# A change to a kernel

A Trainium2 kernel in raw Bass. Each change is traced through the code before it is run; then its result is given, and at the end why.

## The inputs

From the reference program:

~~~python
D_MODEL = 1024
BATCH = 1
SEQ = 256
DEPTH = 2
D_CONV_A = 512
CONV_A_WIDTH = 3
D_CONV_B = 512
CONV_B_WIDTH = 31
N_HEADS = 16
HEAD_DIM = 64
D_ATTN = N_HEADS * HEAD_DIM
BLOCK_Q = 128
N_GROUPS = 4
EXPERTS_PER_GROUP = 8
N_EXPERTS = N_GROUPS * EXPERTS_PER_GROUP
TOP_K = 2
D_EXPERT = 512
ROW_CHUNK = 256
LN_EPS = 1e-5
DEEPNORM_ALPHA = (2 * DEPTH) ** 0.25
DEEPNORM_BETA = (8 * DEPTH) ** -0.25
N_EVEN = (DEPTH + 1) // 2
N_ODD = DEPTH // 2
D_IN_EVEN = 3 * D_CONV_A + 2 * D_CONV_B
D_MIX_EVEN = D_CONV_A + D_CONV_B
RMS_EPS = 1e-6
ROPE_THETA = 500000.0
SSD_HEAD_DIM = 64
SSD_D_INNER = D_MODEL
SSD_HEADS = SSD_D_INNER // SSD_HEAD_DIM
SSD_GROUPS = 4
SSD_D_STATE = 128
SSD_CONV = 4
SSD_CHUNK = 256
SSD_CONV_DIM = SSD_D_INNER + 2 * SSD_GROUPS * SSD_D_STATE
DIL_PAIRS = ((128, 1), (512, 4), (2048, 16))
DIL_HEAD_DIM = 64
DIL_HEADS_PER_GROUP = 8
DIL_HEADS = DIL_HEADS_PER_GROUP * len(DIL_PAIRS)
DIL_QKV = DIL_HEADS * DIL_HEAD_DIM
MOBA_HEAD_DIM = 64
def setup_inputs(seed=0):
    out = dict(first_inputs(seed))
    for name, value in second_inputs(seed + 1).items():
        if name != "x":
            out[name + "_2"] = value
    return out
def setup_inputs(seed=0):
    import zlib
    import numpy as np
    out = dict(_drawn_inputs(seed))
    spreads = {}
    factors = {'even_conv_b_bias': 3.97,
     'even_norm_b_b': 7.411,
     'router_group_b': 8.0,
     'router_expert_b': 6.291,
     'even_conv_b_2': 6.188,
     'even_q_norm_2': 8.0,
     'even_k_norm_2': 8.0,
     'odd_norm_w_2': 5.751,
     'odd_q_norm_2': 8.0,
     'odd_k_norm_2': 8.0}
    for name, (base, spread) in spreads.items():
        noise = np.random.default_rng([zlib.crc32(name.encode()), seed]).standard_normal(out[name].shape)
        drawn = base * np.exp(spread * noise) if base else spread * noise
        out[name] = jnp.asarray(drawn.astype(out[name].dtype))
    for name, factor in factors.items():
        out[name] = (out[name] * factor).astype(out[name].dtype)
    return out
~~~

## The kernel

This version passes the check below. Parts that the changes do not touch are left out, as marked.

~~~python
from contextlib import ExitStack
import numpy as np
import concourse.bass as bass
from concourse import mybir
F32 = mybir.dt.float32
I32 = mybir.dt.int32
ALU = mybir.AluOpType
ACT = mybir.ActivationFunctionType
AX = mybir.AxisListType.X
P = 128
TOK = 256
D = 1024
KT = D // P
# ... lines 14 to 17 left out
QUAD = 4
QUADS = EXPERTS // QUAD
# ... lines 20 to 25 left out
QUAD_CHUNKS = 3 * QUAD
# ... lines 27 to 49 left out
CONV, MOE0, STICK, MOE1, SSD, MOBA = range(6)
# ... lines 51 to 55 left out
    at, out = 0, {}
# ... lines 57 to 77 left out
def constants(c):
    r = np.arange(P)
    row, col = r[:, None], r[None, :]
    def put(name, value, at=0):
# ... lines 82 to 84 left out
    put("ident", row == col)
# ... lines 86 to 113 left out
def build(nc, a, out, first=0, last=5):
    on = range(first, last + 1)
    turns = [n for n in TURNS if int({"x": n[1:], "h": n[1:], "q": "4" if n in
             ("qk0", "qk1", "qk2") else "5"}[n[0]]) in on]
    turn = {n: k for k, n in enumerate(turns)}
    base, at = {}, 0
# ... lines 120 to 122 left out
    in_ring = [g for g in range(at) if not any(g - base[n] in EXTRA for n in (MOE0, MOE1)
# ... lines 124 to 129 left out
    place_of, loads_of, before_in = {}, {}, {}
    held, loaded = {}, [0] * RING
    for g in in_ring:
        n, from_ = seq[g], seq[g] if g < late else seq[late]
        b = (from_ + (n - from_) % LATE_RING) % RING
# ... lines 135 to 142 stand in the diff
    ctx = ExitStack()
    with ctx:
        def sb(name, words, dt=F32):
            return ctx.enter_context(nc.sbuf_tensor(name, [P, words], dt))
        sems = {}
        def sem(name):
            if name not in sems:
                sems[name] = ctx.enter_context(nc.semaphore(name))
            return sems[name]
# ... lines 152 to 158 left out
        ps = ctx.enter_context(nc.psum_tensor("ps", [P, 8, 512], F32))
        def bank(b):
            return ps[:, b, :]
        def C(name):
            return con[:, CONST[name][0]:CONST[name][1]]
        class Region:
            def __init__(self, at=0, whole=None, size=ARENA):
                self.at, self.whole, self.size = at, arena if whole is None else whole, size
# ... lines 167 to 171 left out
        ident, ones = C("ident"), C("ones")
        x = x_w[:, :].rearrange("p (t c) -> p t c", t=2)
        xT = xT_w.rearrange("p (k t) -> p k t", k=KT)
        lnr = ln_w.rearrange("p (r c) -> p r c", r=2)
# ... lines 176 to 181 left out
        mv = sm(4, "p (t s) -> p t s", t=2)
        rstd = sm(2, "p (t s) -> p t s", t=2)
# ... lines 184 to 211 left out
        moved_T = sem("moved_T")
        x_ready = [sem(f"x_ready{t}") for t in range(2)]
# ... lines 214 to 218 left out
        def wait_x(eng, stage, tiles=(0, 1)):
            for t in tiles:
# ... lines 221 to 224 left out
                else:
                    eng.wait_ge(x_ready[t], stage - first)
# ... lines 227 to 239 left out
            def run(self, ins):
                self.add(ins)
                self.settle()
        r = Region()
        cv_mixT = r(KT * TOK, "p (k t) -> p k t", k=KT)
# ... lines 245 to 357 left out
        def layer_no(stage):
            return sum(s in on for s in (MOE0, MOE1) if s <= stage)
# ... lines 360 to 375 left out
        def _(sp):
# ... lines 377 to 379 left out
            def load(g, src):
                if before_in[g] is not None:
                    sp.wait_ge(chunk_done, before_in[g] + 1)
                sp.dma_start(slots[slot(g)], src).then_inc(w_in[slot(g)], 16)
# ... lines 384 to 387 left out
            def experts(stage, layer):
# ... lines 389 to 394 left out
                for j in order:
                    if j == QUAD_CHUNKS - 1:
                        g, src = b0 + j, expert_chunk(layer, 0, j)
                        sp.wait_ge(sem("half_done"), half_no(stage, "first"))
# ... lines 399 to 417 left out
                    elif j == SPARE:
                        sp.wait_ge(sem("logits"), layer_no(stage))
# ... lines 420 to 424 left out
                src = expert_chunk(layer, 1, QUAD_CHUNKS - 1)
# ... lines 426 to 430 left out
                with sp.Fori(2, QUADS) as i:
                    for j in range(QUAD_CHUNKS):
                        b = slot(b0 + QUAD_CHUNKS + j)
                        sp.wait_ge(chunk_done, i * QUAD_CHUNKS + (b0 + j - RING + 1))
                        src = expert_chunk(layer, i, j)
# ... lines 436 to 440 left out
                        else:
                            sp.dma_start(slots[b], src).then_inc(w_in[b], 16)
# ... lines 443 to 483 left out
            sp.wait_ge(x_ready[0], len(on))
            sp.dma_start(out_v[:, 0, :], x[:, 0, :]).then_inc(sem("out_stored"), 16)
            if MOBA in on:
                sp.wait_ge(sem("x_half"), 2 * sum(n < SSD for n in on) + 1)
            else:
                sp.wait_ge(x_ready[1], len(on))
            sp.dma_start(out_v[:, 1, 0:512], x[:, 1, 0:512]).then_inc(sem("out_stored"), 16)
            sp.wait_ge(x_ready[1], len(on))
# ... lines 492 to 494 left out
        def _(pool):
            step = Steps(pool, "pool_step")
            def rotate(grp, gains):
                mul = ALU.mult
                for w in range(2):
# ... lines 500 to 520 left out
                    part = rope_words(grp)
                    for n, (a_, f) in enumerate(((x1, cos), (x2, sin), (x2, cos), (x1, sin))):
                        step.add(pool.tensor_tensor(part[:, n], a_, f, mul))
                    step.settle()
                    step.add(pool.tensor_tensor(x1, part[:, 0], part[:, 1], ALU.subtract))
                    step.add(pool.tensor_tensor(x2, part[:, 2], part[:, 3], ALU.add))
                    step.settle()
                    pool.sem_inc(sem("at_qk"), 1)
            pool.wait_ge(const_in, 32)
            for n, stage in enumerate(on):
                if stage in (CONV, STICK):
                    if n:
                        for t in range(2):
                            pool.wait_ge(x_ready[t], n)
                    for k, v in enumerate((a["ln_mix_g"], a["ln_mix_b"])):
                        pool.dma_start(lnr[:, k, :], v[stage // 2:stage // 2 + 1, :]
                                       .broadcast_to([P, D])).then_inc(ln_in, 16)
                gains = C("qk4") if stage == SSD else C("qk5")
                if stage == SSD:
                    if first < SSD:
                        pool.wait_ge(sem("late_in"), 16 * ((first == CONV) + (first < STICK) + 1))
                    rotate(0, gains)
                    rotate(1, gains)
                    rotate(2, gains)
                if stage == MOBA:
                    rotate(g_no(3), gains)
# ... lines 547 to 560 stand in the diff
            def normed(stage):
                def ready(t, kk):
                    if kk == 0 and stage != first:
                        pe.wait_ge(sem("x_half"), 2 * (stage - first - 1) + t + 1)
                    elif stage != first or kk == 0:
                        wait_x(pe, stage, (t,))
                return ready
            def channels(g, b0):
                arrive(pe, g)
                w = slot8[slot(g)]
                for m in range(4):
                    o = ps[:, b0 + m // 2, (m % 2) * TOK:(m % 2 + 1) * TOK]
                    for k in range(KT):
                        ins = pe.matmul(o, w[:, k, m * P:(m + 1) * P], xT[:, k, :],
                                        start=(k == 0), stop=(k == KT - 1))
                ins.then_inc(chunk_done, 1)
            def tokens(g, b0):
                arrive(pe, g)
                w = slot8[slot(g)]
                for t in range(2):
                    for k in range(KT):
                        ins = pe.matmul(bank(b0 + t), xT[:, k, t * P:(t + 1) * P], w[:, k, :],
                                        start=(k == 0), stop=(k == KT - 1))
                ins.then_inc(chunk_done, 1)
            def keep_warm(n):
                for _ in range(n):
                    pe.matmul(ps[:, 5, 0:TOK], ident, con[:, 0:TOK], start=True, stop=True,
                              skip_group_check=True)
            def residual(t, n):
                pe.matmul(bank(2 * t + n), C("alpha"), x[:, t, n * 512:(n + 1) * 512],
                          start=True, stop=False, skip_group_check=True)
            def output_tile(g0, n_chunks, mixT, c, t, parts=(0, 1), ks=range(4)):
                if t == 0:
                    arrive(pe, g0 + c)
                w = slot4[slot(g0 + c)]
                for n in parts:
                    for k in ks:
                        ins = pe.matmul(bank(2 * t + n), mixT[:, 4 * c + k, t * P:(t + 1) * P],
                                        w[:, k, n * 512:(n + 1) * 512],
                                        start=(c == 0 and k == 0),
                                        stop=(c == n_chunks - 1 and k == 3),
                                        skip_group_check=True)
                if t == 1 and n == 1:
                    ins.then_inc(chunk_done, 1)
                elif t == 0 and c == n_chunks - 1:
                    ins.then_inc(tile_out, 1)
                return ins
            def output(g0, n_chunks, mixT, first_chunk=0, before=lambda c, t: None):
                for c in range(first_chunk, n_chunks):
                    for t in range(2):
                        before(c, t)
                        output_tile(g0, n_chunks, mixT, c, t)
            def conv_mixers():
                g = base[CONV]
                pe.wait_ge(sem("padded"), 1)
                for _ in range(4):
                    pe.matmul(ps[:, 7, 0:TOK], xT[:, 0, 0:P], xT[:, 0, :], start=True, stop=True,
                              skip_group_check=True)
                transposes("x0", x, lambda t, kk: wait_x(pe, CONV, (t,)))
# ... lines 620 to 622 left out
                for k0, k1 in PIECES:
                    if k0:
                        pe.wait_ge(sem("piece_in" if k1 < KT else "late_in"), 16)
                    for m in range(4):
                        for k in range(k0, k1):
                            ins = pe.matmul(ps[:, m, 0:TOK], w[:, k, m * P:(m + 1) * P],
                                            xT[:, k, :], start=(k == 0), stop=(k == KT - 1),
# ... lines 630 to 645 left out
                output_tile(g + 5, 2, cv_mixT, 0, 0, parts=(0,), ks=(0, 1))
                pe.wait_ge(sem("cv_stages"), 4)
                output_tile(g + 5, 2, cv_mixT, 0, 0, parts=(0,), ks=(2, 3))
                pe.wait_ge(sem("cv_centred"), 1)
                for m in range(4):
                    ins = pe.matmul(ps[:, 7, 0:TOK], C("mean"), cv_sq[:, m, :],
                                    start=(m == 0), stop=(m == 3))
                ins.then_inc(sem("cv_summed"), 1)
# ... lines 654 to 661 stand in the diff
                    ins = pe.matmul(ps[:, 4 + 2 * which + j // 2, (j % 2) * TOK:(j % 2 + 1) * TOK],
                                    ident[0:16, r:r + 1].broadcast_to([16, P]),
                                    C("ln_ffn")[0:16, :], start=True, stop=True)
                return ins
            def moe_round(tag, rnd, chunk, arrived, peeled, place, closing=None, counted=None):
# ... lines 667 to 685 left out
                def quad(i, chunk_at, opening=False, closing=None):
                    def spin(b, n=SPINS):
                        if not opening:
                            for _ in range(n):
                                pe.matmul(ps[:, b, 0:TOK], ident, x[:, 0, 0:TOK],
                                          start=True, stop=True, skip_group_check=True)
                    def up(e):
                        if e >= 2:
                            pe.wait_ge(s("hidden_turned"), i * QUAD + (n2 * QUAD + e - 1))
                        for half in range(2):
# ... lines 696 to 702 left out
                            arrived(pe, i, j)
                            w = chunk_at(j)
                            for k in range(4):
# ... lines 706 to 716 left out
                                if opening and j == 0 and k == 1:
                                    ins.then_inc(sem("half_done"), 1)
# ... lines 719 to 723 left out
                    def turn_hidden(e):
                        pe.wait_ge(s("hidden"), i * QUAD + (n2 * QUAD + e + 1))
                        pe.transpose(ps[:, 4 + e % 2, 0:P], hid[:, e % 2, :],
                                     ident).then_inc(s("turning"), 1)
# ... lines 728 to 754 left out
                    for k in range(4):
                        arrived(pe, i, 2 * QUAD + k)
                        w = chunk_at(2 * QUAD + k)
                        for n in range(2):
# ... lines 759 to 769 left out
                            if closing and k == 3 and n == 0:
                                ins.then_inc(sem("half_done"), 1)
# ... lines 772 to 804 left out
            def experts(stage, layer):
                no, name = layer_no(stage), f"x{stage}"
                rw = C("router_w").rearrange("p (l k n) -> p l k n", l=2, k=KT)
                def router(t):
                    for k in range(KT):
                        if t == 0 and k % 4 == 0:
                            wait_T(name, 1 + k // 4)
                        elif k == 0:
                            pe.wait_ge(sem("router_fed"), no)
                        elif k == 4:
                            wait_T(name)
                        ins = pe.matmul(ps[:, 6, t * 36:(t + 1) * 36],
                                        xT[:, k, t * P:(t + 1) * P], rw[:, layer, k, :],
# ... lines 818 to 820 left out
                transposes(name, x, normed(stage), (0,))
                for t in range(2):
                    pe.matmul(ps[:, 6, t * 36:(t + 1) * 36], ones[32:33, :],
                              con[32:33, rb:rb + 36], start=(t == 0), stop=False,
                              skip_group_check=True)
# ... lines 826 to 832 stand in the diff
                residual(1, 0)
                residual(1, 1)
                for _ in range(FRONT_SPINS):
                    pe.matmul(ps[:, 7, 0:TOK], ident, con[:, 0:TOK], start=True, stop=True,
                              skip_group_check=True)
# ... lines 838 to 846 left out
                def arrived(eng, i, j):
                    opening = isinstance(i, int) and i == 0
                    if j == TAIL:
                        eng.wait_ge(sem("m_tail_in"), i * 16 + (16 * QUADS * layer + 16))
                    elif not opening:
                        g = b0 + QUAD_CHUNKS + j
                        eng.wait_ge(w_in[slot(g)], i * (16 * QUAD_CHUNKS // RING)
                                    + 16 * (seq[g] // RING + 1 - QUAD_CHUNKS // RING))
                    elif j in EXTRA:
                        if j == EXTRA[0]:
                            eng.wait_ge(sem("m_extra_in"), 16 * (len(EXTRA) - 1) * (layer + 1))
                        elif j == SPARE:
                            eng.wait_ge(sem("m_spare_in"), 16 * (layer + 1))
                    else:
                        arrive(eng, b0 + j)
# ... lines 862 to 866 left out
                def closing(which):
                    if which == 0 or stage != MOE0 or not turned_raw:
                        norm_rows(layer, which).then_inc(sem("ln_rows"), 1)
                moe_round("m", layer, chunk_done, arrived,
# ... lines 871 to 873 left out
                keep_warm(7 if stage == MOE0 else 9)
# ... lines 875 to 877 left out
                with nc.body(f"pe_more_{layer}", valid_engines=[pe.engine]):
                    pe.sem_inc(sem(f"m{layer}_more_chunk"), 1)
# ... lines 880 to 891 left out
            def stick_breaking():
                g = base[STICK]
                def ready(t, kk):
                    if kk:
                        pe.wait_ge(sem("norm_act"), raw_roots + 3 + t)
                    else:
                        pe.wait_ge(sem("x_half"), 2 * (STICK - first - 1) + t + 1)
                transposes("x2", x, ready if turned_raw else normed(STICK))
# ... lines 900 to 902 left out
                def quarter(c, q):
# ... lines 904 to 907 left out
                    if c < 5:
                        for k in range(KT):
                            ins = pe.matmul(ps[:, 6 + q // 2, (q % 2) * TOK:(q % 2 + 1) * TOK],
                                            w[:, k, q * P:(q + 1) * P], xT[:, k, :],
                                            start=(k == 0), stop=(k == KT - 1))
                    else:
                        t = q // 2
                        for k in range(4 * (q % 2), 4 * (q % 2) + 4):
                            ins = pe.matmul(bank(6 + t), xT[:, k, t * P:(t + 1) * P], w[:, k, :],
# ... lines 917 to 923 stand in the diff
                    elif k == 4:
                        pe.wait_ge(sem("residual_in"), (2 if CONV in on else 0) + 2 - t)
# ... lines 926 to 932 stand in the diff
                    if k == 3 and t == 1:
                        ins.then_inc(sem("half_done"), 1)
                    return ins
                def z(pr):
                    if pr:
# ... lines 938 to 948 left out
                def later(pr):
                    if pr == 0 and first < STICK:
                        pe.wait_ge(sem("late_in"), 16 * ((first == CONV) + 1))
# ... lines 952 to 983 left out
                wait_x(pe, STICK)
# ... lines 985 to 988 left out
                for t in range(2):
                    for k in range(KT):
                        ins = pe.matmul(bank(4 + t), xT[:, k, t * P:(t + 1) * P], w[:, k, :],
# ... lines 992 to 1035 left out
                mix(6)
                out(1, 4)
                later(7)
                out(0, 4)
                out(0, 5)
                out(0, 6)
# ... lines 1042 to 1048 stand in the diff
            def half(kind, g, part, b, ks=range(KT)):
                if part == 0 and ks[0] == 0:
                    if b in holder:
                        pe.wait_ge(sem("at_proj"), holder[b])
                    projected[0] += 1
                    holder[b] = projected[0]
                    arrive(pe, g)
                w = slot8[slot(g)]
                if kind == "gate":
                    ms = (2 * part, 2 * part + 1)
                    if len(ks) < KT:
                        ms = ms[0:1] if ks[0] == 0 else ms[1:]
                    for m in ms:
                        for k in range(KT):
                            ins = pe.matmul(ps[:, b + part, (m % 2) * TOK:(m % 2 + 1) * TOK],
                                            w[:, k, m * P:(m + 1) * P], xT[:, k, :],
                                            start=(k == 0), stop=(k == KT - 1))
                else:
                    for k in ks:
                        ins = pe.matmul(bank(b + part), xT[:, k, part * P:(part + 1) * P],
                                        w[:, k, :], start=(k == 0), stop=(k == KT - 1))
                if part == 1 and ks[-1] == KT - 1:
                    ins.then_inc(chunk_done, 1)
            def seven(g, n):
# ... lines 1073 to 1089 left out
                x1, x2 = xT[:, :, 0:P], xT[:, :, P:TOK]
# ... lines 1091 to 1113 left out
            def attention(grp, ahead, extra=None, opening=False, fills=None, turned=None):
                taken_up = projected[0]
                def ready(t, kk):
# ... lines 1117 to 1120 left out
                parts = [(g, n) for kind, g in ahead if kind != "gate" for n in range(7)]
                begun = []
# ... lines 1123 to 1200 left out
            def ssd_dilated():
                g = base[SSD]
                def ready(t, kk):
                    pe.wait_ge(sem(f"h_ready{t}"), kk + 1)
# ... lines 1205 to 1212 left out
                if first < SSD:
                    pe.wait_ge(sem("late_in"), 16 * ((first == CONV) + (first < STICK) + 1))
# ... lines 1215 to 1295 left out
                parts = [(g + 6 + c, n) for c in range(3) for n in range(7)]
# ... lines 1297 to 1332 left out
            def block_attention():
                g = base[MOBA]
                def ready(t, kk):
                    pe.wait_ge(sem(f"h_ready{t}"), (2 if SSD in on else 0) + kk + 1)
# ... lines 1337 to 1373 left out
                output_tile(g + 8, 2, mixT12, 1, 1, parts=(0,)).then_inc(tile_out, 1)
# ... lines 1375 to 1382 left out
        def _(act):
# ... lines 1384 to 1389 left out
            def move_T(name, dst, scale=1.0, banks=None, order=range(4), moved=moved_T,
                       at=range(4)):
                for b in banks or (0, 1):
                    act.wait_ge(transposed, 4 * turn[name] + order.index(b) + 1)
                    kk = b % 2
                    act.activation(dst[:, 4 * kk:4 * kk + 4, (b // 2) * P:(b // 2 + 1) * P],
                                   bank(at[b]).rearrange("p (k c) -> p k c", k=4), ACT.Copy,
                                   scale=scale).then_inc(moved, 1)
# ... lines 1398 to 1407 left out
            def conv_mixers():
                g = base[CONV]
                move_T("x0", xT, banks=(0, 2))
                for c in range(2):
                    done(g + c)
                    src = bank(6).rearrange("p (m t) -> p m t", m=2) if c else ps[:, 0:2, 0:TOK]
# ... lines 1414 to 1424 left out
                act.activation(cv_a.rearrange("p (b m) t -> p b (m t)", b=2), two_banks(4),
                               ACT.Copy).then_inc(sem("cv_act_out"), 1)
                taps = C("conv_a").rearrange("p (m k) -> p m k", m=4)
                act.wait_ge(sem("cv_stages"), 1)
                for m in range(4):
                    act.activation(cv_y[:, m, :], cv_apad[:, m, 0:TOK], ACT.Copy,
# ... lines 1431 to 1435 left out
                for m in range(4):
                    act.activation(cv_mixT[:, 4 + m, :], cv_g[:, m, :], ACT.Silu,
# ... lines 1438 to 1441 left out
                if MOE0 not in on:
                    root(1, 1)
            def moe_round(tag, rnd, chunk, first_chunk):
# ... lines 1445 to 1449 left out
                def move_xg(count, ks=slice(4, 8), words=slice(0, 512)):
                    act.wait_ge(s("gathered"), count)
                    act.activation(xg[:, ks, :],
                                   ps[:, 7, words].rearrange("p (k s) -> p k s", s=P),
                                   ACT.Copy).then_inc(s("xg_high"), 1)
# ... lines 1455 to 1458 left out
                def quad(i, closing=False):
                    def move_hidden(e):
                        act.wait_ge(s("turning"), i * QUAD + (n2 * QUAD + e + 1))
                        act.activation(hidT[:, e, :], ps[:, 4 + e % 2, 0:P],
                                       ACT.Copy).then_inc(s("hidden_turned"), 1)
# ... lines 1464 to 1470 left out
                    act.activation(back, ps[:, 4, 0:TOK], ACT.Copy).then_inc(s("back_moved"), 1)
# ... lines 1472 to 1474 left out
                    if closing:
                        act.wait_ge(sem("ln_rows"), 2 * rnd + 1)
                        act.activation(lnr[:, 0, :].rearrange("p (n c) -> p n c", n=2),
                                       two_banks(4), ACT.Copy).then_inc(sem("ln_gain_moved"), 1)
                        act.wait_ge(sem("half_done"), half_no((MOE0, MOE1)[rnd], "last"))
                    else:
                        act.wait_ge(chunk, i * QUAD_CHUNKS + (first_chunk + QUAD_CHUNKS))
                    act.activation(yg[:, 0:512], bank(6), ACT.Copy).then_inc(s("yg_moved"), 1)
                with act.Fori(0, QUADS - 1 if main else QUADS) as i:
                    quad(i)
                if main:
                    quad(QUADS - 1, closing=True)
            def experts(stage, layer):
# ... lines 1488 to 1496 stand in the diff
                act.activation(dexp[:, :, 0], gap, ACT.Exp).then_inc(sem("exp_out"), 1)
                silu_table()
                moe_round("m", layer, chunk_done, base[stage])
                act.wait_ge(sem("m_counted"), layer + 1)
                n = act.value_load(cnt_i[0:1, :], min_val=0, max_val=TOK)
# ... lines 1502 to 1509 left out
            def stick_breaking():
                g = base[STICK]
                if turned_raw:
                    for t in range(2):
                        roots[0] += 1
                        act.wait_ge(sem("norm_dve"), roots[0])
                        act.activation(x[:, t, 512:], bank(2 * t + 1), ACT.Identity,
                                       bias=shift[:, t, 0:1], scale=rstd[:, t, 0:1])\
                            .then_inc(sem("norm_act"), 1)
                    cols = C("ffn_cols")
                    for b in (0, 2):
                        act.wait_ge(transposed, 4 * turn["x2"] + b + 1)
                        for k in range(4):
                            ins = act.activation(
                                xT[:, k, (b // 2) * P:(b // 2 + 1) * P],
                                bank(b)[:, k * P:(k + 1) * P], ACT.Identity,
                                bias=cols[:, KT + k:KT + k + 1], scale=cols[:, k:k + 1])
                        ins.then_inc(moved_T, 1)
                else:
                    move_T("x2", xT)
                def take(c):
# ... lines 1531 to 1533 left out
                    if kind == 2:
                        ins = act.activation(sk_v[:, :, half * 512:(half + 1) * 512],
                                             two_banks(b), ACT.Copy)
                    else:
                        m = KT * kind + 4 * half
                        ins = act.activation(
                            sk_qk[:, m:m + 4].rearrange("p (b m) t -> p b (m t)", b=2),
                            two_banks(b), ACT.Copy, scale=1.0 if kind else 0.125)
# ... lines 1542 to 1660 left out
            def spread(grp):
                act.activation(at_wx[grp % 2].rearrange("p t (h d) -> p (t h) d", d=64),
                               at_wt[:, grp].rearrange("p t h -> p (t h)").unsqueeze(2)
                               .broadcast_to([P, 16, 64]), ACT.Copy).then_inc(sem("at_wx"), 1)
            def rms(stage):
                for t in range(2):
                    wait_x(act, stage, (t,))
                    act.activation(junk[:, t, :], x[:, t, :], ACT.Square,
                                   accum_out=mv[:, t, 0:1]).then_inc(sem("h_sq"), 1)
                    root(1, 2 + t)
            def move_scaled(name, column, moved=moved_T):
                act.wait_ge(transposed, 4 * turn[name] + 2)
# ... lines 1673 to 1675 left out
                ins.then_inc(moved, 1)
            def ssd_dilated():
                g = base[SSD]
                rms(SSD)
                if first < SSD:
                    act.wait_ge(sem("late_in"), 16 * ((first == CONV) + (first < STICK) + 1))
# ... lines 1682 to 1689 left out
                for c in range(4):
# ... lines 1691 to 1693 left out
                    for m in range(4):
                        src = ps[:, 4 + 2 * (c % 2) + m // 2, (m % 2) * TOK:(m % 2 + 1) * TOK]
# ... lines 1696 to 1794 left out
        def _(dve):
            step = Steps(dve, "dve_step")
            mul, add, sub, eq = ALU.mult, ALU.add, ALU.subtract, ALU.is_equal
# ... lines 1798 to 1800 left out
            def move_T(name, dst, banks=(2, 3), column=None, order=range(4), at=range(4),
                       gain=None):
                for b in banks:
                    kk = b % 2
                    dve.wait_ge(transposed, 4 * turn[name] + order.index(b) + 1)
                    o = dst[:, 4 * kk:4 * kk + 4, (b // 2) * P:(b // 2 + 1) * P]
                    i = bank(at[b]).rearrange("p (k c) -> p k c", k=4)
                    if gain is not None:
                        ins = dve.tensor_scalar(o, i, gain, 0.125, mul, mul)
                    elif column is None:
                        ins = dve.tensor_copy(o, i)
                    else:
                        f = column[:, 4 * kk:4 * kk + 4].unsqueeze(2).broadcast_to([P, 4, P])
                        ins = dve.tensor_tensor(o, i, f, mul)
                    ins.then_inc(moved_T, 1)
# ... lines 1816 to 1827 left out
            def root_end(o, n, at=0):
                v, y, w = root_parts(o, at)
                dve.wait_ge(sem("norm_act"), n)
                if o.shape[1] == 1:
                    step.run(dve.scalar_tensor_tensor(w, v, y, y, mul, mul))
                    step.run(dve.tensor_scalar(o, w, 1.5, y, add, mul))
                    return
                step.run(dve.tensor_tensor(w, v, y, mul))
                step.run(dve.tensor_tensor(w, w, y, mul))
                step.run(dve.scalar_tensor_tensor(o, w, 1.5, y, add, mul))
            def inv_root(o, i, scale, eps):
                root_end(o, root_begin(o, i, scale, eps))
            def add_residual(stage, t, b):
                dve.wait_ge(sem("half_done"), half_no(stage, "out"))
                dve.scalar_tensor_tensor(two_banks(b), x[:, t].rearrange("p (n c) -> p n c", n=2),
                                         float(ALPHA), two_banks(b), mul, add)\
                    .then_inc(sem("residual_in"), 1)
            def half_statistics(at, t, n):
                step.add(dve.bn_stats(stats[:, t, n, :], bank(at[t] + n)))
            def layer_norm(stage, before_last=lambda: None):
                mixer = stage in (CONV, STICK)
                begun = {}
                at = STICK_OUT if stage == STICK else (0, 2)
                def arrived(t):
                    if stage in (MOE0, MOE1):
                        dve.wait_ge(sem("m_scattered"), SCATTERS * layer_no(stage) - 1 + t)
                    elif t == 0:
                        dve.wait_ge(tile_out, out_no(stage))
# ... lines 1856 to 1863 stand in the diff
                def centred(t):
                    if mixer:
                        dve.wait_ge(ln_in, 32 * sum(n in (CONV, STICK) for n in on if n <= stage))
                    else:
                        dve.wait_ge(sem("ln_gain_moved"), layer_no(stage))
                    gain = lnr[:, 0, :].rearrange("p (n c) -> p n c", n=2)
                    step.add(dve.scalar_tensor_tensor(
                        x[:, t].rearrange("p (n c) -> p n c", n=2), two_banks(at[t]),
                        mv[:, t, 0:1], gain, sub, mul))
                def scaled(t):
                    root_end(rstd[:, t], begun[t], t)
                    if t:
                        before_last()
                    if not mixer:
                        dve.wait_ge(sem("ln_rows"), 2 * layer_no(stage))
                    for n in range(2):
                        part = x[:, t, n * 512:(n + 1) * 512]
                        bias = lnr[:, 1, n * 512:(n + 1) * 512] if mixer else bank(6 + n)
                        ins = dve.scalar_tensor_tensor(part, part, rstd[:, t, 0:1], bias, mul,
                                                       add)
                        ins.then_inc(x_ready[t] if n else sem("x_half"), 1)
                arrived(0)
                statistics(0)
                if stage == MOE0 and turned_raw:
                    arrived(1)
                    statistics(1)
                    for t in range(2):
                        root_end(rstd[:, t], begun[t], t)
                        roots[0] += 1
                        dve.scalar_tensor_tensor(shift[:, t], mv[:, t, 0:1], -1.0, rstd[:, t], mul,
                                                 mul).then_inc(sem("norm_dve"), 1)
                        dve.tensor_scalar(x[:, t, 0:512], bank(2 * t), mv[:, t, 0:1],
                                          rstd[:, t, 0:1], sub, mul).then_inc(sem("x_half"), 1)
                    return
                centred(0)
                if stage in (MOE0, MOE1):
# ... lines 1900 to 1911 stand in the diff
                        if k:
                            step.settle_but(len(tiles) - 1)
                            ins = dve.scalar_tensor_tensor(
                                dst[:, m, :], src[:, m, k:k + TOK], w[:, m * n + k:m * n + k + 1],
                                dst[:, m, :], mul, add)
                        elif bias is not None:
                            ins = dve.tensor_scalar(dst[:, m, :], src[:, m, 0:TOK],
                                                    w[:, m * n:m * n + 1], bias[:, m:m + 1],
                                                    mul, add)
                        else:
                            ins = dve.tensor_scalar(dst[:, m, :], src[:, m, 0:TOK],
                                                    w[:, m * n:m * n + 1], None, mul)
                        step.add(ins)
            def conv_mixers():
                g = base[CONV]
                dve.memset(xT[:, 0, :], 0.0).then_inc(sem("padded"), 1)
                step.add(dve.memset(cv_gpad[:, :, 0:CONV_B - 1], 0.0))
                step.add(dve.memset(cv_apad[:, :, 0:CONV_A - 1], 0.0))
                move_T("x0", xT, banks=(1, 3))
                sig = cv_sig.rearrange("p (m t) -> p m t", m=4)
                def gated(c):
                    dve.wait_ge(chunk_done, g + c + 1)
                    dve.wait_ge(sem("cv_act_out"), c + 1)
                    src = bank(7).rearrange("p (m t) -> p m t", m=2) if c else ps[:, 2:4, 0:TOK]
                    dve.tensor_tensor(cv_gpad[:, 2 * c:2 * c + 2, CONV_B - 1:], src,
# ... lines 1937 to 1945 left out
                taps(cv_gpad, cv_g, C("conv_b"), CONV_B, range(1, TAPS_APART), tiles=(2, 3))
# ... lines 1947 to 1954 left out
                dve.sem_inc(sem("cv_stages"), 1)
# ... lines 1956 to 1959 left out
                for b in range(2):
                    m = slice(2 * b, 2 * b + 2)
                    dve.tensor_tensor(cv_mixT[:, m, :],
                                      bank(4 + b).rearrange("p (m t) -> p m t", m=2),
# ... lines 1964 to 1966 left out
                step.run(dve.tensor_tensor(
                    cv_g, cv_g, ps[:, 6:7, 0:TOK].broadcast_to([P, 4, TOK]), sub))
# ... lines 1969 to 1975 left out
                add_residual(CONV, 1, 2)
                layer_norm(CONV)
# ... lines 1978 to 1982 left out
            def moe_round(tag, rnd, chunk, first_chunk, weigh=None):
# ... lines 1984 to 2001 left out
                def quad(i, closing=False):
# ... lines 2003 to 2018 left out
                    else:
                        dve.wait_ge(s("scattered"), SCATTERS * (rnd + 1) - 3)
                        half_statistics((0, 2), 0, 0)
                    dve.wait_ge(chunk, i * QUAD_CHUNKS + (first_chunk + QUAD_CHUNKS))
                    dve.tensor_copy(yg[:, 512:], bank(7)).then_inc(s("yg_moved"), 1)
                    if closing:
                        dve.wait_ge(s("scattered"), SCATTERS * (rnd + 1) - 2)
                        half_statistics((0, 2), 1, 0)
                        step.settle()
                with dve.Fori(0, QUADS - 1 if main else QUADS) as i:
                    quad(i)
                if main:
                    quad(QUADS - 1, closing=True)
# ... lines 2032 to 2038 stand in the diff
                four, rv4 = [P, 2, 4, 8], C("rev4").unsqueeze(1).broadcast_to([P, 2, 4])
                rv8 = C("rev8").unsqueeze(1).unsqueeze(1).broadcast_to(four)
                el = lg[:, :, 4:36].rearrange("p t (g j) -> p t g j", g=4)
                tie, one, lower, second = eights
                of_group = g1h.unsqueeze(3).broadcast_to(four)
# ... lines 2044 to 2048 left out
                dve.tensor_tensor(ge_m, lg[:, :, 0:4], gm.broadcast_to([P, 2, 4]), sub)\
# ... lines 2050 to 2078 left out
                step.run(dve.tensor_tensor(apart, best[:, 1], best[:, 0], sub))
# ... lines 2080 to 2129 left out
            def stick_breaking():
                g = base[STICK]
                if turned_raw:
                    cols = C("ffn_cols")
                    for b in (1, 3):
                        dve.wait_ge(transposed, 4 * turn["x2"] + b + 1)
# ... lines 2136 to 2140 left out
                        ins.then_inc(moved_T, 1)
                    dve.wait_ge(sem("ln_gain_moved"), layer_no(MOE0))
                    dve.wait_ge(sem("ln_rows"), 2 * layer_no(MOE0))
                    for t in range(2):
                        step.add(dve.tensor_tensor(x[:, t], x[:, t], lnr[:, 0, :], mul))
                    for t in range(2):
                        step.settle_but(1 - t)
                        dve.tensor_tensor(x[:, t].rearrange("p (n c) -> p n c", n=2),
                                          x[:, t].rearrange("p (n c) -> p n c", n=2),
                                          two_banks(6), add).then_inc(x_ready[t], 1)
# ... lines 2151 to 2185 left out
                if first < STICK:
                    dve.wait_ge(sem("late_in"), 16 * ((first == CONV) + 1))
# ... lines 2188 to 2223 left out
            def x_sums(name):
# ... lines 2225 to 2227 left out
                if name == "h5":
                    dve.wait_ge(sem("h5_moved"), 1)
                    dve.wait_ge(moved_T, 4 * turn[name] + 3)
                    dve.sem_inc(moved_T, 1)
                else:
                    dve.wait_ge(moved_T, 4 * turn[name] + 4)
# ... lines 2234 to 2240 left out
            summed = [0]
            def w_sums(upto):
                for n in range(summed[0], min(upto, 4 * len(sevens))):
# ... lines 2244 to 2260 left out
                    dve.tensor_tensor(w_sum[n % W_SUMS], a_, b_, sub).then_inc(sem("w_sums"), 1)
# ... lines 2262 to 2284 left out
            def attention(grp, out_g, mask, g_ahead=None, between=lambda pr: None,
                          last=lambda: None, turned=lambda: None):
# ... lines 2287 to 2376 left out
            def ssd_dilated():
# ... lines 2378 to 2383 left out
                if first < SSD:
                    dve.wait_ge(sem("late_in"), 16 * ((first == CONV) + (first < STICK) + 1))
# ... lines 2386 to 2486 left out
                dve.sem_inc(sem("norm_dve"), 1)
                dve.sem_inc(sem("ss_y"), 1)
                roots[0] += 1
                ss_rooted = roots[0]
                def between(pr):
# ... lines 2492 to 2497 left out
                    elif pr:
# ... lines 2499 to 2503 left out
                        if pr == 4:
                            step.settle()
                            dve.sem_inc(sem("ss_y"), 1)
# ... lines 2507 to 2536 left out
                def normed(t):
                    rms_begin(2, t)
                    rms_norm(2, t)
                finish(SSD, normed if MOBA in on else lambda t: None)
            def finish(stage, after=lambda t: None):
                for t in range(2):
                    if t == 0:
                        dve.wait_ge(tile_out, out_no(stage))
                    elif stage == MOBA:
                        dve.wait_ge(tile_out, out_no(stage) + 1)
                        dve.tensor_tensor(x[:, t, 0:512], bank(2 * t), x[:, t, 0:512], add)\
                            .then_inc(sem("x_half"), 1)
                        dve.wait_ge(chunk_done, base[stage] + STAGE_CHUNKS[stage])
                        dve.tensor_tensor(x[:, t, 512:], bank(2 * t + 1), x[:, t, 512:], add)\
                            .then_inc(x_ready[t], 1)
# ... lines 2552 to 2555 left out
                    dve.tensor_tensor(xt, two_banks(2 * t), xt, add).then_inc(x_ready[t], 1)
# ... lines 2557 to 2609 left out
            if first != CONV:
                wait_x(dve, first)
# ... lines 2612 to 2616 left out
def stream(w_in, columns, w_out):
    halves = [c if isinstance(c, tuple) else (c, c + 256) for c in columns]
# ... lines 2619 to 2622 left out
def streams(a):
# ... lines 2624 to 2627 left out
    last = down[:, :, 3].reshape(2, QUADS, P, QUAD, 2, 512).transpose(0, 1, 2, 4, 3, 5)
# ... lines 2629 to 2692 left out
~~~

## The check

Each version is built for the chip and then run in the instruction-level simulator with its race detector on. The run must end, and the outputs must be finite and agree with the reference within bounds. A version can fail by a data race, a semaphore race, a deadlock, NaN or inf, wrong values, a read of memory that it has not written, or a refusal by the build. The simulator fills memory that was never written with NaN and refuses most reads of bytes that still belong to an earlier tile.

## Change 1, to the kernel above

~~~diff
--- before.py
+++ after.py
@@ -135,8 +135,10 @@
         loaded[b] += 1
         place_of[g], loads_of[g], before_in[g] = b, loaded[b], held.get(b)
         held[b] = g
-    halves = [(n, what) for n, what in ((CONV, "out"), (MOE0, "first"), (MOE0, "last"),
-                                        (STICK, "out"), (MOE1, "first"), (MOE1, "last"))
+    halves = [(n, what) for n, what in ((CONV, "out"), (CONV, "summed"),
+                                        (MOE0, "first"), (MOE0, "last"),
+                                        (STICK, "out"), (STICK, "summed"),
+                                        (MOE1, "first"), (MOE1, "last"))
               if n in on]
     def half_no(stage, what):
         return halves.index((stage, what)) + 1
@@ -547,14 +549,17 @@
                     rotate(g_no(4), gains)
         @block.tensor
         def _(pe):
-            def transposes(name, src, ready=lambda t, kk: None, tiles=(0, 1), at=range(4)):
+            def transposes(name, src, ready=lambda t, kk: None, tiles=(0, 1), at=range(4),
+                           last_two=None):
                 for b in [2 * t + kk for t in tiles for kk in range(2)]:
                     t, kk = b // 2, b % 2
                     ready(t, kk)
                     for j in range(4):
                         k = 4 * kk + j
-                        ins = pe.transpose(bank(at[b])[:, j * P:(j + 1) * P],
-                                           src[:, t, k * P:(k + 1) * P], ident)
+                        o = bank(at[b])[:, j * P:(j + 1) * P]
+                        if k >= 6 and t and last_two is not None:
+                            o = bank(last_two)[:, (k - 6) * P:(k - 5) * P]
+                        ins = pe.transpose(o, src[:, t, k * P:(k + 1) * P], ident)
                     ins.then_inc(transposed, 1)
             def wait_T(name, n=4):
                 pe.wait_ge(moved_T, 4 * turn[name] + n)
@@ -654,8 +659,11 @@
                 output_tile(g + 5, 2, cv_mixT, 0, 0, parts=(1,)).then_inc(sem("half_done"), 1)
                 output_tile(g + 5, 2, cv_mixT, 0, 1)
                 pe.wait_ge(sem("cv_mixed"), 4)
-                output(g + 5, 2, cv_mixT, 1,
-                       lambda c, t: pe.wait_ge(sem("residual_in"), t + 1))
+                pe.wait_ge(sem("residual_in"), 1)
+                output_tile(g + 5, 2, cv_mixT, 1, 0)
+                pe.wait_ge(sem("residual_in"), 2)
+                output_tile(g + 5, 2, cv_mixT, 1, 1, parts=(0,)).then_inc(sem("half_done"), 1)
+                output_tile(g + 5, 2, cv_mixT, 1, 1, parts=(1,))
             def norm_rows(layer, which):
                 for j in range(4):
                     r = 8 * layer + 4 * which + j
@@ -826,7 +834,7 @@
                 router(0)
                 wait_x(pe, stage, (0,))
                 residual(0, 0)
-                transposes(name, x, normed(stage), (1,))
+                transposes(name, x, normed(stage), (1,), last_two=4)
                 router(1).then_inc(sem("logits"), 1)
                 residual(0, 1)
                 wait_x(pe, stage, (1,))
@@ -917,7 +925,7 @@
                                             start=(k == 0), stop=(k == KT - 1))
                     if q == 3:
                         ins.then_inc(chunk_done, 1)
-                def out(t, k):
+                def out(t, k, parts=(0, 1)):
                     c = k // 4
                     if k == 0:
                         pe.wait_ge(sem("sk_taken"), 6 if t == 0 else 3)
@@ -926,7 +934,7 @@
                     arrive(pe, g + 6 + c)
                     pe.wait_ge(sem("sk_oT"), k + 1)
                     w = slot4[slot(g + 6 + c)]
-                    for n in range(2):
+                    for n in parts:
                         ins = pe.matmul(bank(STICK_OUT[t] + n), sk_mixT[:, k, t * P:(t + 1) * P],
                                         w[:, k % 4, n * 512:(n + 1) * 512], start=(k == 0),
                                         stop=(k == KT - 1), skip_group_check=True)
@@ -1042,7 +1050,10 @@
                 mix(7)
                 out(0, 7).then_inc(tile_out, 1)
                 for k in (5, 6, 7):
-                    ins = out(1, k)
+                    ins = out(1, k, (0,))
+                ins.then_inc(sem("half_done"), 1)
+                for k in (5, 6, 7):
+                    ins = out(1, k, (1,))
                 ins.then_inc(chunk_done, 1)
             projected = [0]
             holder = {}
@@ -1488,9 +1499,12 @@
                 move_T(f"x{stage}", xT, banks=(0, 1))
                 if stage != first:
                     root(1, 1)
-                move_T(f"x{stage}", xT, banks=(2,), moved=sem("router_fed"))
-                act.wait_ge(sem("router_fed"), layer_no(stage))
-                act.sem_inc(moved_T, 1)
+                name = f"x{stage}"
+                move_T(name, xT, banks=(2,), moved=sem("router_fed"))
+                act.wait_ge(transposed, 4 * turn[name] + 4)
+                act.activation(xT[:, 6:8, P:TOK],
+                               bank(4)[:, 0:TOK].rearrange("p (k c) -> p k c", k=2),
+                               ACT.Copy).then_inc(moved_T, 1)
                 act.wait_ge(sem("exp_arg"), 2 * layer_no(stage) - 1)
                 act.activation(ge, ge_m, ACT.Exp).then_inc(sem("exp_out"), 1)
                 act.wait_ge(sem("exp_arg"), 2 * layer_no(stage))
@@ -1856,8 +1870,14 @@
                     else:
                         dve.wait_ge(chunk_done, base[stage] + STAGE_CHUNKS[stage])
                 def statistics(t):
-                    for n in range(2) if mixer else (1,):
-                        half_statistics(at, t, n)
+                    if mixer and t:
+                        dve.wait_ge(sem("half_done"), half_no(stage, "summed"))
+                        half_statistics(at, t, 0)
+                        arrived(t)
+                        half_statistics(at, t, 1)
+                    else:
+                        for n in range(2) if mixer else (1,):
+                            half_statistics(at, t, n)
                     step.settle()
                     step.run(dve.bn_aggr(mv[:, t, :], stats[:, t].rearrange("p n s -> p (n s)")))
                     begun[t] = root_begin(rstd[:, t], mv[:, t, 1:2], 1.0, LN_EPS, t)
@@ -1900,12 +1920,21 @@
                     arrived(1)
                     statistics(1)
                     scaled(0)
+                    centred(1)
+                    scaled(1)
                 else:
                     scaled(0)
-                    arrived(1)
                     statistics(1)
-                centred(1)
-                scaled(1)
+                    for n in range(2):
+                        part = x[:, 1, n * 512:(n + 1) * 512]
+                        step.run(dve.scalar_tensor_tensor(
+                            part, bank(at[1] + n), mv[:, 1, 0:1],
+                            lnr[:, 0, n * 512:(n + 1) * 512], sub, mul))
+                        if n == 0:
+                            root_end(rstd[:, 1], begun[1], 1)
+                        dve.scalar_tensor_tensor(part, part, rstd[:, 1, 0:1],
+                                                 lnr[:, 1, n * 512:(n + 1) * 512], mul, add)\
+                            .then_inc(x_ready[1] if n else sem("x_half"), 1)
             def taps(src, dst, w, n, which, bias=None, tiles=range(4)):
                 for k in which:
                     for m in tiles:
@@ -2032,7 +2061,10 @@
             def experts(stage, layer):
                 no = layer_no(stage)
                 dve.memset(rankm[:, :, 32:], 0.0).then_inc(sem("padded"), 1)
-                move_T(f"x{stage}", xT, banks=(3,))
+                dve.wait_ge(transposed, 4 * turn[f"x{stage}"] + 4)
+                dve.tensor_copy(xT[:, 4:6, P:TOK],
+                                bank(3)[:, 0:TOK].rearrange("p (k c) -> p k c", k=2))\
+                    .then_inc(moved_T, 1)
                 dve.wait_ge(sem("padded"), no + (first == CONV))
                 dve.wait_ge(sem("logits"), no)
                 lg = ps[:, 6, 0:72].rearrange("p (t n) -> p t n", t=2)
~~~

### Trace

1. The hunks in order.
- `halves` gains (CONV,"summed") and (STICK,"summed"); the `half_done` numbering moves.
- `transposes(last_two)`: for t=1, k=6,7 go to `bank(last_two)[:, 0:256]`.
- PE conv output: chunk 1 written out, new `half_done` increment after bank 2.
- PE `experts`: `last_two=4`.
- STICK `out` gets `parts`; tile 1, k=5..7, split by bank with a new `half_done` increment.
- ACT `experts`: the `router_fed` wait and `sem_inc(moved_T)` removed; copy of bank 4 into `xT[:, 6:8, P:TOK]` increments `moved_T`.
- DVE `statistics(1)` for mixers: waits on "summed", then `arrived(t)`.
- DVE mixer tile 1: centred and scaled half by half.
- DVE `experts`: copies `bank(3)[:, 0:TOK]` into `xT[:, 4:6, P:TOK]`.

2. `half_done` numbers with all stages on: CONV out 1, summed 2, MOE0 first 3, last 4, STICK out 5, summed 6, MOE1 first 7, last 8. PE increments in program order: conv `parts=(1,)` of chunk 0 (1), new conv line (2), `opening and j == 0 and k == 1` (3), `closing and k == 3 and n == 0` (4), `k == 3 and t == 1` (5), new STICK line (6), then 7 and 8. Every printed waiter uses `half_no`. All increments sit on matmuls, and the Trainium skill (TensorE: Matmul & The Clock Gate) states that matmuls start and end in program order, so each count names one instruction.

3. Double increments? `output_tile(.., 1, 1, parts=(0,))`: t=1, n=0, so neither `t == 1 and n == 1` nor `t == 0` fires, and the instruction carries only `half_done`. `parts=(1,)` ends with n=1 and gives `chunk_done` once, as before; tile 0 gives `tile_out`. In STICK, `k == 3` is not among 5..7. The waits `residual_in` 1 and 2 are those of the old lambda. Counts are unchanged.

4. Accumulation flags. Conv: `start=(c == 0 and k == 0)` is false for c=1 and the matmul order is unchanged. STICK: bank `STICK_OUT[1]` gets k=5,6,7, then bank `STICK_OUT[1]+1` gets k=5,6,7; separate banks, `start` only at k=0. The waits on `sk_oT` 6, 7, 8 repeat at values already met. Each bank's sum keeps its order.

5. `statistics(1)` for CONV. DVE reads bank 2 after `half_done >= 2`, while PE may still write bank 3: different banks. Bank 3 is read after `arrived(1)`, `chunk_done >= base + STAGE_CHUNKS`. Is DVE's own `add_residual(CONV, 1, 2)` write to banks 2,3 ordered before the read? `residual_in` 2 → PE matmul → `half_done` 2 → DVE. For STICK the same holds with count 6, which follows the last matmul into `at[1]`. The external `arrived(1)` was removed only on the mixer branch; the MOE branch and `turned_raw` path keep theirs.

6. The split of tile 1. n=0: centred by `step.run` (settled), `root_end` ends in `step.run`, then scale, `x_half` +1. n=1: centred from `bank(at[1]+1)`, scale, `x_ready[1]` +1. The counts equal those of `scaled(1)`. Removed waits: `ln_in` is still waited in `centred(0)` with the same value; `before_last()` is dropped for mixers, harmless for `layer_norm(CONV)`, while the STICK call is left out. One PSUM tensor input per instruction; `mv` and `rstd` are pointer scalars.

7. A new overlap: `x_half` now fires before DVE reads `bank(at[1]+1)`. For MOE0, PE order is: b0→bank 0, b1→bank 1, router(0) bank 6, `residual(0,0)` bank 0, b2→bank 2 after `x_half` 2, b3→banks 3,4 after `x_ready[1]`. Bank 2's last DVE read (centred n=0) precedes `x_half`; bank 3's precedes `x_ready[1]`. That closes CONV→MOE0. For STICK→MOE1, b2 writes bank 2 before `x_ready[1]`; a conflict needs `STICK_OUT[1]+1 == 2`. The value of `STICK_OUT` is left out.

8. Bank 4 as transpose target. In CONV its printed readers are ACT's `two_banks(4)` copy and DVE's `bank(4 + b)` product, both upstream of `cv_mixT` and so of the output matmuls, which precede the transposes on PE. In MOE1, if `STICK_OUT` covers bank 4, its reads precede `x_ready[1]`, which PE waits at b3 (`kk=1`, `wait_x`). Bank 3 holds k=4,5 in columns 0:256, bank 4 holds k=6,7 in 0:256: exactly what the two copies read. The increment on k=7 covers both by in-order completion. Shapes are [128,2,128] on both sides.

9. `moved_T` within the turn, base T=`4*turn`. ACT: b0 → T+1, b1 → T+2; b2 → `router_fed`; ACT's bank 4 copy and DVE's bank 3 copy give T+3 and T+4 in either order. Four increments remain. Waits: `router(0)` at T+1 and T+2; both later increments need `transposed` T+4, issued by PE after those waits, so they cannot fill the count. `router(1)` waits `router_fed` at k=0 and T+4 at k=4; T+4 needs all four. No printed wait in `experts` uses T+3; the one in `x_sums` belongs to "h5".

10. What went with the removed `act.wait_ge(router_fed)`? T+4 used to imply b2's copy had finished, and it still does: ACT's bank 4 copy, which gives one of the four increments, comes after b2's copy on ACT. On PE the `router_fed` wait at k=0 and the T+4 wait at k=4 of `router(1)` precede everything later, so `residual(1,0)` into bank 2 and `residual(1,1)` into bank 3 follow the reads of those banks. ACT's neighbours write `xT[:, 0:4, P:TOK]` and `xT[:, 6:8, P:TOK]`: disjoint, no read between. `xT[:, 4:8, P:TOK]` has two writers on disjoint k. Its old readers are earlier PE matmuls, finished before the transpose that releases the copies.

11. Later writers of bank 4 include `turn_hidden`, the `back` source and left-out lines of `experts` and `moe_round`, all on PE after `router(1)`'s `wait_T(name)`, which includes ACT's read. ACT reads bank 4 while DVE reads bank 3 and PE writes bank 6; the Trainium skill (PSUM — Partial Sum Buffer) makes collisions a matter of bank and quadrant, and these differ. The transpose leaves bits in bank 4; printed users overwrite it by transpose or `start=True`.

12. Deadlock? ACT waits `transposed` T+4, which needs `x_ready[1]`, which needs `root_end` on `norm_act`; ACT's `root(1, 1)` stands before that wait. DVE's "summed" wait needs `residual_in` 2, issued by DVE earlier in program order. No cycle shows.

13. Weighing. No printed line gives a certain fault. Open points lie in left-out lines: `STICK_OUT`, and whether STICK passes `before_last`. The riskiest new access is ACT's read of bank 4, ordered after the transposes by `act.wait_ge(transposed, 4 * turn[name] + 4)` and before reuse by `wait_T(name)` at k=4 of `router(1)`. The version is expected to pass.

Verdict before the run: it passes the check (chance of passing: 77 in 100).

### Result

The version passed the check. It also gave the right result on a Trainium2 chip.

## Why change 1 passed

A near version failed with a data race:

~~~text
PsumBankConflict: PSUM bank conflict (core 0): Activation READ(ps) and the earlier DVE READ(ps) both use PSUM bank 3, partitions 0-31, and nothing orders them: the earlier instruction is DVE instruction #170 and engine Activation is only synchronized with DVE instructions through #168.
Prior Instruction I-7322 : DVE TensorCopy wait:S[transposed]>=8 out=[dt.float32@spare_set+1152:[[4096, 128], [256, 2], [1, 128]]] in=[dt.float32@ps_set+1536:[[4096, 128], [1, 256]]]  update:S[moved_T]++1
[cut]
~~~

From that version to this one:

~~~diff
--- before.py
+++ after.py
@@ -550,5 +550,6 @@
         @block.tensor
         def _(pe):
-            def transposes(name, src, ready=lambda t, kk: None, tiles=(0, 1), at=range(4)):
+            def transposes(name, src, ready=lambda t, kk: None, tiles=(0, 1), at=range(4),
+                           last_two=None):
                 for b in [2 * t + kk for t in tiles for kk in range(2)]:
                     t, kk = b // 2, b % 2
@@ -556,6 +557,8 @@
                     for j in range(4):
                         k = 4 * kk + j
-                        ins = pe.transpose(bank(at[b])[:, j * P:(j + 1) * P],
-                                           src[:, t, k * P:(k + 1) * P], ident)
+                        o = bank(at[b])[:, j * P:(j + 1) * P]
+                        if k >= 6 and t and last_two is not None:
+                            o = bank(last_two)[:, (k - 6) * P:(k - 5) * P]
+                        ins = pe.transpose(o, src[:, t, k * P:(k + 1) * P], ident)
                     ins.then_inc(transposed, 1)
             def wait_T(name, n=4):
@@ -832,5 +835,5 @@
                 wait_x(pe, stage, (0,))
                 residual(0, 0)
-                transposes(name, x, normed(stage), (1,))
+                transposes(name, x, normed(stage), (1,), last_two=4)
                 router(1).then_inc(sem("logits"), 1)
                 residual(0, 1)
@@ -1501,5 +1504,5 @@
                 act.wait_ge(transposed, 4 * turn[name] + 4)
                 act.activation(xT[:, 6:8, P:TOK],
-                               bank(3)[:, TOK:].rearrange("p (k c) -> p k c", k=2),
+                               bank(4)[:, 0:TOK].rearrange("p (k c) -> p k c", k=2),
                                ACT.Copy).then_inc(moved_T, 1)
                 act.wait_ge(sem("exp_arg"), 2 * layer_no(stage) - 1)
~~~

The change splits the evacuation of the last transposed block between two engines. Both wait on the same count, `4 * turn[name] + 4` of `transposed` (8 in the message), and neither waits on the other, so the two copies can run together. The riskiest place is therefore which PSUM banks they read.

In the near version k=4..7 all went to bank 3: DVE read `bank(3)[:, 0:TOK]` and ACT read `bank(3)[:, TOK:]`. The message names that pair: an Activation read and DVE TensorCopy I-7322, whose input starts at 1536 = 3 × 512 and spans 256 columns, both on bank 3. The Trainium skill (PSUM — Partial Sum Buffer) states the deciding rule: two engines on one bank and quadrant collide, read against read and on disjoint columns too. Message and page agree.

`last_two=4` sends k=6,7 to `bank(4)[:, 0:256]`, and ACT reads `bank(4)[:, 0:TOK]`, so the banks differ. `wait_T(name)` at `k == 4` of `router(1)` needs both copies, which holds later PE writes to banks 3 and 4 back. Before the change only DVE's `move_T(..., banks=(3,))` evacuated that block.

The chip run gave the right result; the near version's behaviour on the chip is not run.

The trace in hindsight. The forecast was right. Step 11 decided it: ACT reads bank 4 while DVE reads bank 3, tested against the bank and quadrant rule. Step 8 matched the columns, and steps 9 and 10 closed `moved_T` and the removed `router_fed` wait.

Steps 6, 7 and 8 rested on left-out lines (STICK's `before_last`, the value of `STICK_OUT`); step 11 did so for the later writers of bank 4 in `moe_round`, and step 12 for the body of `root`. The pass settles these for the check: no conflict on bank 2 at STICK→MOE1, no harm from the dropped `before_last()`, no deadlock. The values themselves stay unprinted.

To carry over. When one PSUM evacuation is split between ScalarE and VectorE behind the same wait, check that the two parts lie in different banks or quadrants; disjoint columns of one bank still conflict, even for two reads. A bank borrowed for this needs its earlier readers and its next writer ordered as well.
